# A change to a kernel

A Trainium2 kernel in raw Bass. Each change is traced through the code before it is run; then its result is given, and at the end why.

## The inputs

From the reference program:

~~~python
D_MODEL = 1024
BATCH = 1
SEQ = 512
DEPTH = 1
GRID_W = 64
CTX_LEN = 256
N_Q_HEADS = 8
N_KV_HEADS = 2
HEAD_DIM = 64
GROUP = N_Q_HEADS // N_KV_HEADS
ATTN_DIM = N_Q_HEADS * HEAD_DIM
KV_DIM = N_KV_HEADS * HEAD_DIM
CONV_DIM = D_MODEL - ATTN_DIM
MIX_DIM = ATTN_DIM + CONV_DIM
CONV_K = 3
OFF_K = ATTN_DIM
OFF_V = OFF_K + KV_DIM
OFF_B = OFF_V + KV_DIM
OFF_C = OFF_B + CONV_DIM
OFF_U = OFF_C + CONV_DIM
MIX_IN_DIM = OFF_U + CONV_DIM
D_FF = 2816
N_MOD = 9
ROPE_THETA = 10000.0
Q_BLOCK = 128
ATTN_SCALE = HEAD_DIM ** -0.5
EPS = 1e-6
D_MIX = D_MODEL
RET_HEADS = 4
RET_WIDTH = D_MIX // 2
RET_DK = RET_WIDTH // RET_HEADS
RET_DV = RET_WIDTH // RET_HEADS
GLA_HEADS = 4
GLA_WIDTH = D_MIX - RET_WIDTH
GLA_DV = GLA_WIDTH // GLA_HEADS
GLA_DK = GLA_DV // 2
GLA_RANK = 16
GLA_GATE_NORM = 16.0
CHUNK = 64
ROPE_BASE = 10000.0
N_KEYS = 128
N_EXPERTS = N_KEYS * N_KEYS
PEER_HEADS = 8
PEER_TOPK = 16
PEER_DQ = 256
PEER_BLOCK = 128
N_MOD_2 = 6
IN_COLS = sum(IN_SIZES)
def setup_inputs(seed=0):
    out = dict(first_inputs(seed))
    for name, value in second_inputs(seed + 1).items():
        if name != "x":
            out[name + "_2"] = value
    return out
def setup_inputs(seed=0):
    import zlib
    import numpy as np
    out = dict(_drawn_inputs(seed))
    spreads = {}
    factors = {'norm_ffn1': 4.836,
     'q_norm': 8.0,
     'k_norm': 8.0,
     'attn_out_norm': 3.888,
     'conv_out_norm': 3.896,
     'norm_ffn2': 5.283,
     'norm1_w_2': 5.11,
     'norm2_w_2': 4.561,
     'gla_gk_bias_f_2': 7.121,
     'gla_gk_bias_b_2': 7.716,
     'norm_f_w_2': 2.837}
    for name, (base, spread) in spreads.items():
        noise = np.random.default_rng([zlib.crc32(name.encode()), seed]).standard_normal(out[name].shape)
        drawn = base * np.exp(spread * noise) if base else spread * noise
        out[name] = __import__('jax').numpy.asarray(drawn.astype(out[name].dtype))
    for name, factor in factors.items():
        out[name] = (out[name] * factor).astype(out[name].dtype)
    return out
~~~

## The kernel

This version passes the check below. Parts that the changes do not touch are left out, as marked.

~~~python
from contextlib import ExitStack
import concourse.bass as bass
import numpy as np
from concourse import mybir
F32 = mybir.dt.float32
F32R = mybir.dt.float32r
U32 = mybir.dt.uint32
I32 = mybir.dt.int32
ALU = mybir.AluOpType
ACT = mybir.ActivationFunctionType
AX_X = mybir.AxisListType.X
ds = bass.ds
P = 128
D = 1024
KD = D // P
T = 512
C = 256
TC = T + C
HALF = TC // 2
FF = 2816
FT = FF // P
EPS = 1e-6
W_RING = 4
TILE = KD * P
SLOT = 4096
# ... lines 26 to 41 left out
PEER_H, PEER_K, N_KEYS = 8, 16, 128
SLOTS = PEER_H * PEER_K
N_HEADS = 4 * PEER_H
N_PICKS = N_HEADS * PEER_K
# ... lines 46 to 48 left out
UNIT = {}
_at = 0
for _name, _n in (("tokens", 6), ("ffn1_in", 44), ("ffn1_out", 16), ("q", 4), ("k", 1), ("v", 1), ("gb", 4), ("vT", 1),
                  ("gc", 4), ("u", 4), ("rope_q", 4), ("rope_k", 1), ("kdup", 2), ("scores", 32),
# ... lines 53 to 61 stand in the diff
                       ("mix_in", [UNIT[n] + t for n, m in (("q", 4), ("k", 1), ("v", 1), ("gb", 4), ("gc", 4), ("u", 4)) for t in range(m)]),
                       ("mix_out", [UNIT["mix_out"] + t for t in range(KD)]),
                       ("ffn2_in", [UNIT["ffn2_in"] + f // 2 for f in range(2 * FT)]),
# ... lines 65 to 71 stand in the diff
TILE_FREE = [0] * W_RING + TILE_END[:-W_RING]
for _stage, _behind in (("mix_in", "q"), ("proj", "tokens2")):
    for _s in range(W_RING):
        TILE_FREE[TILE_OF[_stage] + _s] = UNIT[_behind]
ROWS = {}
# ... lines 77 to 85 left out
CONST = {}
# ... lines 87 to 100 left out
def constants():
    t = np.zeros((P, N_CONST), np.float32)
    def put(name, value):
        at, n = CONST[name]
# ... lines 105 to 129 left out
    for name, dim, place in (("pairs", HD, (p % 64) // 2), ("halves", 128, p % 64)):
        n = dim // 4
        inv = (np.float32(10000.0) ** (-np.arange(n, dtype=np.float32) / n)).astype(np.float32)
        ang = np.concatenate([(tok // 64).astype(np.float32)[:, None] * inv,
                              (tok % 64).astype(np.float32)[:, None] * inv], 1).T
        rope += [np.cos(ang)[place], np.sin(ang)[place]]
    dist = np.arange(N_DIST)[None, :] - 384 - p[:, None]
    return {"const": t, "dist": dist.astype(np.float32), "rope": np.concatenate(rope, 1).astype(np.float32)}
def grouped(inputs):
    out = {}
    for name in ("w_ada", "w_mod_2"):
# ... lines 141 to 146 stand in the diff
    with ExitStack() as ctx:
        def sb(name, cols, dt=F32, parts=P):
            return ctx.enter_context(nc.sbuf_tensor(name, [parts, cols], dt))
        def sb_split(name, cols):
            at = -(-nc.sbuf_base // 32) * 32
            return sb(name, cols), nc.alloc_sbuf_tensor_at(name + "_parts", [P, cols], F32R, offset=at)
# ... lines 153 to 156 left out
        acc = pb("acc", [P, 4, 512])
# ... lines 158 to 161 left out
        resid = sb("resid", KD * TC)
        hid, hid_parts = sb_split("hid", 2 * KD * TC)
        wring, wring_parts = sb_split("wring", 2 * SLOT)
        modw = sb("modw", 2 * TILE)
        arena, arena_parts = sb_split("arena", 17148)
# ... lines 167 to 172 left out
        rstd = sb("rstd", TC)
# ... lines 174 to 180 left out
        def c_(name, parts=P):
            at, n = CONST[name]
            return cst[0:parts, at:at + n]
        def v_(name, j=0, n=1):
            at = ROWS[name][0] + j
            return vec[:, at:at + n]
        ident, ones = c_("ident"), c_("ones")
        x_ = resid[:, :].rearrange("p (j t) -> p j t", j=KD)
        lo768 = hid[:, KD * TC:].rearrange("p (j t) -> p j t", j=KD)
        lo512 = hid[:, KD * TC:KD * TC + KD * T].rearrange("p (j t) -> p j t", j=KD)
        Wlo = wring[:, 0:SLOT].rearrange("p (s k n) -> p s k n", s=W_RING, k=KD)
        hi768r, lo768r = (hid_parts[:, KD * TC * i:KD * TC * (i + 1)].rearrange("p (j t) -> p j t", j=KD) for i in range(2))
        hi512r, lo512r = (hid_parts[:, KD * TC * i:KD * TC * i + KD * T].rearrange("p (j t) -> p j t", j=KD) for i in range(2))
        Wlor, Whir = (wring_parts[:, SLOT * i:SLOT * (i + 1)].rearrange("p (s k n) -> p s k n", s=W_RING, k=KD) for i in range(2))
        mix_hir, mixTr, y_hir, yTr = (arena_parts[:, at:at + KD * T].rearrange("p (j t) -> p j t", j=KD) for at in (0, 11272, 4096, 0))
        Wf = wring[:, :].rearrange("p (s n) -> p s n", s=2)[:, :, 0:FT * P].rearrange("p s (f n) -> p s f n", f=FT)
# ... lines 197 to 202 left out
        def ar(at, *shape):
            n = int(np.prod(shape))
            v = arena[:, at:at + n]
            if len(shape) == 2:
                return v.rearrange("p (a b) -> p a b", a=shape[0])
            if len(shape) == 3:
                return v.rearrange("p (a b c) -> p a b c", a=shape[0], b=shape[1])
            return v
        def hi(at, *shape):
            n = int(np.prod(shape))
            v = hid[:, at:at + n]
            if len(shape) == 2:
                return v.rearrange("p (a b) -> p a b", a=shape[0])
            if len(shape) == 3:
                return v.rearrange("p (a b c) -> p a b c", a=shape[0], b=shape[1])
            return v
# ... lines 219 to 234 left out
        lr = modw[0:32, 2 * T:2 * T + TC]
        dist, cos_halves, sin_halves = hi(0, N_DIST), hi(1152, T), hi(1664, T)
        DX, DC = hi(3072, 2, N_DX), hi(4864, 2, N_DC)
        la = hi(6144, 2 * 2, TC).rearrange("p (d a) t -> p d a t", d=2)
        retP = hi(9216, 2, T)
        gG, gE, gkt, gS = ar(6144, 2, TC), ar(7680, 2, TC), ar(9216, 2, T), ar(10240, 2, NCH, P)
# ... lines 241 to 257 stand in the diff
        def pm(at, n):
            return hid[:, 10240 + at:10240 + at + n]
        s_less = pm(256, 256)
        onehot = pm(512, 512)
# ... lines 262 to 271 left out
        w_loaded = [sem(f"w_loaded{i}") for i in range(W_RING)]
        w_high, w_ready = sem("w_high"), sem("w_ready")
        f_loaded = [sem(f"f_loaded{i}") for i in range(2)]
# ... lines 275 to 278 left out
        acc_ready = sem("acc_ready")
        acc_free = [sem(f"acc_free{i}") for i in range(2)]
        rows_zeroed, vec_turned, vec_ready, cond_ready = sem("rows_zeroed"), sem("vec_turned"), sem("vec_ready"), sem("cond_ready")
        sq_ready, sq_used, rstd_ready = sem("sq_ready"), sem("sq_used"), sem("rstd_ready")
        h_scaled, h_ready, x1_ready = sem("h_scaled"), sem("h_ready"), sem("x1_ready")
# ... lines 284 to 296 left out
        rowsrc_ready, tile_read = sem("rowsrc_ready"), sem("tile_read")
        pair_loaded = [sem(f"pair_loaded{i}") for i in range(N_PAIRS)]
# ... lines 299 to 317 left out
        def emptied(eng, u):
            eng.wait_ge(acc_free[u % 2], u // 2 + CREDIT)
        @block.tensor
        def _(pe):
            n = Tally()
            for p in range(2):
                pe.sem_inc(acc_free[p], 1)
            def begin(u):
                pe.wait_ge(acc_free[u % 2], u // 2 + 1)
                return 2 * (u % 2)
            def product(o, w, x, k, last):
                return nc.tensor.matmul(o, w, x, start=(k == 0), stop=(k == last))
            def stat(tiles, t, weights):
                for j in range(tiles):
                    pe.wait_ge(sq_ready, n.sq + 1)
                    if j == 0 and n.job:
                        pe.wait_ge(rstd_ready, n.job)
                    s = n.sq % 2
                    if t == T:
                        mm = product(sums[:, 0, :], weights, sq[:, s, 0:T], j, tiles - 1)
                    else:
                        for hf in range(2):
                            mm = product(sums[:, hf, 0:HALF], weights, sq[:, s, hf * HALF:(hf + 1) * HALF], j, tiles - 1)
                    mm.then_inc(sq_used, 1)
                    n.sq += 1
                n.job += 1
# ... lines 344 to 395 left out
            def ffn_in(name, width, halves, h_before, mods=False):
                units = 2 * halves
                high, low = (hi768r, lo768r) if halves == 2 else (hi512r, lo512r)
                base, s0 = UNIT[name], TILE_OF[name]
                def step(i, blk):
                    for q in range(units):
                        sub, hf = q // halves, q % halves
                        u0 = base + q
                        b = 2 * (u0 % 2)
                        pe.wait_ge(acc_free[u0 % 2], i * halves + (u0 // 2 + 1))
                        for m in range(2):
                            s = s0 + 2 * sub + m
                            if hf == 0:
                                pe.wait_ge(w_ready, i * 4 + (s + 1))
                            for k in range(KD):
                                if isinstance(i, int) and q == 0 and m == 0:
                                    pe.wait_ge(h_ready, h_before + k + 1)
                                at = slice(hf * width, (hf + 1) * width)
                                mm = split_product(acc[:, b + m, 0:width], s % W_RING, k, P, high[:, k, at], low[:, k, at], k == 0, k == KD - 1)
                        mm.then_inc(acc_ready, 1)
                        if mods:
                            mod_later(q % 2, i * 2 + (FIRST_GROUPS + q // 2), blk, i * 64 + 16 * (q + 1), isinstance(i, int) and q == 0, 1 if isinstance(i, int) else 0)
                step(0, 0)
                if mods:
                    for start, stop, blk in ((1, ADA_STEPS, 0), (ADA_STEPS, FT // 2, 1)):
                        with pe.Fori(start, stop) as i:
                            step(i, blk)
                else:
                    with pe.Fori(1, FT // 2) as i:
                        step(i, 0)
            def ffn_out(name, width, halves, ff, uses, mods=False):
                base = UNIT[name]
                def step(i, p):
                    pe.wait_ge(f_loaded[p], i * 32 + (uses * 128 + 32))
                    for hf in range(halves):
                        u0 = base + p * halves + hf
                        b = 2 * (u0 % 2)
                        pe.wait_ge(acc_free[u0 % 2], i * halves + (u0 // 2 + 1))
                        for f in range(FT):
                            mm = product(acc[:, b, 0:width], Wf[:, p, f, :],
                                         ff[:, f, hf * width:(hf + 1) * width], f, FT - 1)
                        mm.then_inc(acc_ready, 1)
                    if mods:
                        mod_later(p, i + OUT_HALVES // 2, 1, i * 32 + 16 * (2 * FT + p + 1), stage=2 if isinstance(i, int) else 0)
                emptied(pe, base - 1)
                emptied(pe, base - 2)
                pairs(pe, 8, step, first=2 * mods)
# ... lines 443 to 446 left out
            def feature_tile(u, s, high, low, width=T, halves=1, cols=P, arriving=None, order=range(KD)):
                b = begin(u)
                pe.wait_ge(w_ready, s + 1)
                for hf in range(halves):
                    for i, k in enumerate(order):
                        if arriving and hf == 0:
                            pe.wait_ge(arriving[0], arriving[1] + i + 1)
                        at = slice(hf * width, (hf + 1) * width)
                        mm = split_product(acc[0:cols, b + hf, 0:width], s % W_RING, k, cols, high[:, k, at], low[:, k, at], i == 0, i == KD - 1)
                mm.then_inc(acc_ready, 1)
# ... lines 457 to 513 left out
            def outputs(h):
# ... lines 515 to 518 left out
                at, kv = 64 * (h % 2), h // 4
# ... lines 520 to 531 left out
            for t in range(KD):
                feature_tile(UNIT["mix_out"] + t, TILE_OF["mix_out"] + t, mix_hir, mixTr,
                             arriving=(y_ready, 0) if t == 0 else None, order=(4, 5, 6, 7, 0, 1, 2, 3))
# ... lines 535 to 565 left out
            for t in range(8):
                src = rq[:, t, :] if t < 4 else rk[:, t - 4, 0:T]
# ... lines 568 to 571 left out
            for u in range(4):
                b = begin(UNIT["decay"] + u)
                at = (u // 2) * 256 + (u % 2) * P
# ... lines 575 to 580 left out
            def ret_scores(u):
                h, r = u // 6, u % 6
                b = begin(UNIT["ret"] + u)
                nc.tensor.matmul(acc[:, b, :], rk[:, h, r * P:(r + 1) * P], rq[:, h, :],
                                 start=True, stop=True).then_inc(acc_ready, 1)
# ... lines 586 to 602 left out
            for d in range(2):
                base = UNIT[f"gla{d}"]
                for pr in range(2):
# ... lines 606 to 610 left out
                    mm.then_inc(acc_ready, 1)
# ... lines 612 to 614 left out
                for pr in range(2):
                    for hh in range(2):
                        h, at = 2 * pr + hh, pr * P + hh * 64
# ... lines 618 to 620 left out
                mm.then_inc(acc_ready, 1)
                for pr in range(2):
                    b = begin(base + 3 + pr)
                    for c in range(NCH):
                        rows = slice(64 * (c % 2), 64 * (c % 2) + 64)
                        for hh in range(2):
                            h, at = 2 * pr + hh, pr * P + hh * 64
# ... lines 628 to 630 left out
                    mm.then_inc(acc_ready, 1)
# ... lines 632 to 643 left out
                for h in range(4):
# ... lines 645 to 648 left out
                    mm.then_inc(acc_ready, 1)
                    if h == 0:
                        pe.wait_ge(gla_states, 12 * (d + 1))
                        emptied(pe, base + 3)
                        emptied(pe, base + 4)
                    else:
                        gla_out(h - 1)
                gla_out(3)
            pe.wait_ge(o_copied, 16)
            for h in range(4):
# ... lines 659 to 689 stand in the diff
                    mm = nc.tensor.transpose(acc[:, b + j // 4, (j % 4) * P:(j % 4 + 1) * P], x_[:, j, t * P:(t + 1) * P], ident)
                mm.then_inc(acc_ready, 1)
            pe.wait_ge(rowsrc_ready, 16)
# ... lines 693 to 699 stand in the diff
            emptied(pe, UNIT["rows"] + 1)
            def weighted(n):
                b, at = 2 * (n // SLOTS % 2), n % SLOTS
                pe.wait_ge(diag_ready, n + 1)
                for hf in range(2):
                    mm = nc.tensor.matmul(acc[:, b + hf, :], diag[n % N_DIAG], pair[n % N_PAIRS][:, D + hf * 512:D + (hf + 1) * 512],
# ... lines 706 to 712 left out
        def _(act):
# ... lines 714 to 718 left out
            def run(o, i, func, **kw):
                return nc.scalar.activation(o, i, func, **kw)
            def unit(u):
                act.wait_ge(acc_ready, u + 1)
                return 2 * (u % 2)
            def wide(b, cols=1024):
                return acc[:, b:b + 2, :].rearrange("p a n -> p (a n)")[:, 0:cols]
            def halves(o):
                return o.rearrange("p (a t) -> p a t", a=2)
            def stat(tiles, t, source, used=0, meanwhile=()):
                for j in range(tiles):
                    if n.sq >= 2:
                        act.wait_ge(sq_used, n.sq - 1)
                    run(sq[:, n.sq % 2, 0:t], source(j), ACT.Square).then_inc(sq_ready, 1)
                    n.sq += 1
                for s in meanwhile:
                    high_part(s)
                act.wait_ge(sq_used, n.sq)
                o, mean = (logs[:, 0:T], sums[:, 0, :]) if t == T else (halves(logs[:, :]), sums[:, :, 0:HALF])
                link(run(o, mean, ACT.Ln, bias=c_("eps")))
                if used:
                    act.wait_ge(normed, used)
                run(rstd[:, 0:t], logs[:, 0:t], ACT.Exp, scale=-0.5).then_inc(rstd_ready, 1)
            def shift(norm, high, low, tile, t, stage):
                act.wait_ge(mods_ready, stage)
# ... lines 744 to 749 left out
            def high_part(s, turn=0):
                act.wait_ge(w_loaded[s % W_RING], turn * 16 + (s // W_RING + 1) * 16)
                cols = 32 if s == TILE_OF["w_out"] - 1 else P
                run(Whir[:, s % W_RING, :, 0:cols], Wlo[:, s % W_RING, :, 0:cols], ACT.Copy).then_inc(w_high, 1)
# ... lines 754 to 757 left out
            def high_of(dst, src, j):
                run(dst[:, j, :], src[:, j, :], ACT.Copy).then_inc(y_high, 1)
# ... lines 760 to 764 left out
            def silus(name, width, halves, mods=False):
                base, s0, units = UNIT[name], TILE_OF[name], 2 * halves
                def step(i, w=None):
                    for q in range(units):
                        u0 = base + q
                        act.wait_ge(acc_ready, i * units + (u0 + 1))
                        run(sg[:, u0 % 2, 0:width], acc[:, 2 * (u0 % 2), 0:width], ACT.Silu).then_inc(silu_ready, 1)
# ... lines 772 to 795 left out
            at, rows = ROWS["conv_w"]
            act.dma_start(rows1[at:at + rows, :], a["conv_w"].rearrange("l k (j q) -> (l k j) q", q=P)).then_inc(vec_loaded, 16)
            for name in ("q_norm", "k_norm"):
                for hf in range(2):
                    at = ROWS[name][0]
# ... lines 801 to 835 left out
            def take(name, t, o, func=ACT.Copy, cols=T):
                u = UNIT[name] + t
                b = unit(u)
                src = acc[:, b, 0:T] if cols == T else acc[:, b:b + 2, 0:HALF]
                run(o, src, func).then_inc(acc_free[u % 2], 1)
# ... lines 841 to 869 left out
            for step in range(32 + 4):
# ... lines 871 to 885 left out
                if step >= 7 and (step - 7) % 4 == 0 or step == 35:
                    h = (step - 7) // 4
                    act.wait_ge(o_ready, h + 1)
                    rows = slice(64 * (h % 2), 64 * (h % 2) + 64)
# ... lines 890 to 949 left out
            for u in range(4):
# ... lines 951 to 955 left out
                run(soft, soft, ACT.Ln, bias=1.0).then_inc(ln_ready, 1)
            for s in range(TILE_OF["w_out"], TILE_OF["w_out"] + W_RING):
                high_part(s)
            def ret_out(h):
                act.wait_ge(o_ready, 8 + 6 * (h + 1))
                run(rq[:, h, :], [misc, mod_ps][h % 2][:, :], ACT.Copy).then_inc(o_copied, 1)
# ... lines 962 to 977 left out
            for d in range(2):
# ... lines 979 to 985 left out
                if d:
                    act.wait_ge(acc_ready, UNIT["gla0"] + 2)
                run(e, g, ACT.Exp, scale=1.0 / GATE_NORM).then_inc(gla_exp, 1)
                act.wait_ge(gla_qk, 6 * d + 4)
                run(e, g, ACT.Exp, scale=-1.0 / GATE_NORM).then_inc(gla_exp, 1)
                act.wait_ge(gla_arg, 2 * d + 2)
                run(gE, gE, ACT.Exp, scale=1.0 / GATE_NORM).then_inc(gla_exp, 1)
                for pr in range(2):
                    u = base + pr
                    b = unit(u)
                    run(gkd_tok[:, :, pr * P:(pr + 1) * P], wide(b, 6 * P).rearrange("p (r n) -> p r n", r=6),
                        ACT.Copy).then_inc(acc_free[u % 2], 1)
            banks = [mod_ps[:, :], misc[:, :], sums[:, 0, :], sums[:, 1, :]]
            for h in range(4):
                act.wait_ge(gla_o, 4 + h + 1)
                run(og[:, h, :], banks[h], ACT.Copy).then_inc(o_copied, 1)
# ... lines 1002 to 1004 left out
            for h in range(4):
# ... lines 1006 to 1008 left out
                stat(1, T, head, 17 + h)
                if h:
                    high_of(y_hir, yT, 4 + h - 1)
            act.wait_ge(normed, 17 + 4)
# ... lines 1013 to 1038 stand in the diff
                act.wait_ge(dots_done, first + BATCH)
                run(p_act[:, part], p_dot[:, part], ACT.Gelu).then_inc(gelu_ready, 1)
                act.wait_ge(weights_ready, first // BATCH + 1)
                for n in range(first, first + BATCH):
                    if n >= N_DIAG:
                        act.wait_ge(up_used, n - N_DIAG + 1)
                    run(diag[n % N_DIAG], ident, ACT.Copy, scale=p_w[:, n % PEER_K:n % PEER_K + 1]).then_inc(diag_ready, 1)
# ... lines 1046 to 1053 stand in the diff
                if i + 2 < N_HEADS:
                    softmax_exp(i + 2)
                expert_weights(i, 3)
                if i % PEER_H == 1 and i > PEER_H:
                    final_std(i // PEER_H - 1)
            final_std(3)
        @block.vector
        def _(dve):
# ... lines 1062 to 1067 left out
            def unit(u):
                dve.wait_ge(acc_ready, u + 1)
                return 2 * (u % 2)
            def free(ins, u):
                ins.then_inc(acc_free[u % 2], 1)
            def wide(b, cols=1024):
                return acc[:, b:b + 2, :].rearrange("p a n -> p (a n)")[:, 0:cols]
            def halves(o):
                return o.rearrange("p (a t) -> p a t", a=2)
            def stat():
                n.job += 1
                dve.wait_ge(rstd_ready, n.job)
            def scale(norm, high, low, part, t, tile):
                kinds = ((0, 0, T), (1, T, TC))[:1 if t == T else 2]
                for j in range(KD + 1):
                    if j < KD:
                        for c, lo, up_to in kinds:
                            ins = V.scalar_tensor_tensor(low[:, j, lo:up_to], x_[:, j, lo:up_to], gain[:, norm, j, c:c + 1], rstd[:, lo:up_to],
                                                         ALU.mult, ALU.mult)
                        ins.then_inc(h_scaled, 1)
                    if j >= 1:
                        dve.wait_ge(h_high, 8 * norm + j)
                        for c, lo, up_to in kinds:
                            ins = V.scalar_tensor_tensor(part[:, j - 1, lo:up_to], low[:, j - 1, lo:up_to],
                                                         mod[:, tile + j - 1, c:c + 1], high[:, j - 1, lo:up_to], ALU.add, ALU.subtract)
                        ins.then_inc(h_ready, 1)
# ... lines 1094 to 1096 left out
            def modulation(stage, first, last, gain_of, half_of):
                dve.wait_ge(mod_turned, last // 4)
# ... lines 1099 to 1101 left out
                for norm, name, tile in gain_of:
                    ins = V.scalar_tensor_tensor(gain[:, norm], mod[:, tile:tile + KD, :], 1.0,
# ... lines 1104 to 1107 left out
                dve.wait_ge(mods_ready, stage)
# ... lines 1109 to 1111 left out
            def swiglu(name, width, sides, done, mods=False):
                units, base = 2 * sides, UNIT[name]
                def step(i):
                    for q in range(units):
                        u0 = base + q
# ... lines 1117 to 1125 left out
            def residual(name, sides, ffn, mods=False):
                base = UNIT[name]
                def step(i, p):
                    for hf in range(sides):
                        u0 = base + p * sides + hf
                        dve.wait_ge(acc_ready, i * 2 * sides + (u0 + 1))
                        at, b = 0, 2 * (u0 % 2)
# ... lines 1133 to 1191 left out
            for t in range(5):
                width, dst = (T, qT[:, t, :]) if t < 4 else (TC, kT)
# ... lines 1194 to 1267 left out
            def take(name, t, o, src):
                u = UNIT[name] + t
                b = unit(u)
                free(V.tensor_copy(o, src(b)), u)
# ... lines 1272 to 1319 left out
            for d in range(2):
# ... lines 1321 to 1345 left out
                for pr in range(2):
                    if d == 0:
                        G4 = chunks(gG[:, pr, 0:T])
                        V.tensor_tensor(chunks(gE[:, pr, 0:T]), G4[:, :, CHUNK - 1:CHUNK].to_broadcast([P, NCH, CHUNK]), G4, ALU.subtract)
                        ins = V.tensor_tensor(gE[:, pr, T:TC], gG[:, pr, TC - 1:TC].to_broadcast([P, C]), gG[:, pr, T:TC], ALU.subtract)
                    else:
                        ins = V.tensor_tensor(gE[:, pr, :], gG[:, pr, :], la[:, d, pr, :], ALU.subtract)
# ... lines 1353 to 1362 left out
                for pr in range(2):
                    u = base + 3 + pr
                    b = unit(u)
                    for i in range(NCH - 1):
                        c = order[i]
                        ins = V.scalar_tensor_tensor(gS[:, pr, order[i + 1], :], gS[:, pr, c, :], gla_decay[:, pr, c:c + 1],
# ... lines 1369 to 1383 left out
                low_of(yTr, yT, y_hir, h, 8 + h + 1)
            for h in range(4):
                head_norm(og[:, h, :], yT[:, 4 + h, :])
                if h:
# ... lines 1388 to 1405 stand in the diff
                at = i % PEER_H * 256 + m * P
                return s_all[:, i // PEER_H, at:at + P]
# ... lines 1408 to 1413 stand in the diff
            def without_best_keys(i):
                tops(i, 1)
                for m in range(2):
# ... lines 1417 to 1454 left out
            def one_hots(i):
                tops(i, 10)
                V.tensor_tensor(pick, cand_no.unsqueeze(2).to_broadcast([P, 32, 16]),
                                c_("iota16").unsqueeze(1).to_broadcast([P, 32, 16]), ALU.is_equal).then_inc(topk_step, 1)
            def picked_keys(i):
                tops(i, 11)
                for m in range(2):
                    half = pick[:, 16 * m:16 * m + 16, :]
                    ins = V.tensor_tensor(half, half, key_no[:, 16 * m:16 * m + 16].unsqueeze(1).to_broadcast([P, 16, 16]), ALU.mult)
# ... lines 1464 to 1489 left out
                picked_keys(i)
                key_numbers(i)
                expert_numbers(i)
# ... lines 1493 to 1498 stand in the diff
            def weights(i, b):
                part = slice(b * BATCH, (b + 1) * BATCH)
                dve.wait_ge(gelu_ready, i * (PEER_K // BATCH) + b + 1)
                V.tensor_tensor(p_w[:, part], p_act[:, part], g_all[:, i * PEER_K + b * BATCH:i * PEER_K + (b + 1) * BATCH],
# ... lines 1503 to 1508 stand in the diff
                dve.wait_ge(tile_read, CREDIT + t + 1)
                link(V.tensor_tensor(res, res, sum_, ALU.add))
                V.scalar_tensor_tensor(sum_, res, 1.0, res, ALU.mult, ALU.mult, accum_out=p_ssq).then_inc(ssq_ready, 1)
                dve.wait_ge(fstd_ready, t + 1)
                link(V.reciprocal(p_rstd, p_std))
                V.scalar_tensor_tensor(res, res, p_rstd, nfrow, ALU.mult, ALU.mult).then_inc(fin_ready, 1)
            def head(i):
# ... lines 1516 to 1560 left out
                if more:
                    expert_numbers(j)
                dot(i, 14)
                if more:
# ... lines 1565 to 1578 stand in the diff
                    finish(i // PEER_H - 1)
            finish(3)
        @block.gpsimd
        def _(pool):
            def low_part(s, turn=0):
                pool.wait_ge(w_high, turn * W_RING + (s + 1))
                p, cols = s % W_RING, 32 if s == TILE_OF["w_out"] - 1 else P
                nc.gpsimd.tensor_tensor(Wlor[:, p, :, 0:cols], Wlo[:, p, :, 0:cols], Whir[:, p, :, 0:cols],
                                        ALU.subtract).then_inc(w_ready, 1)
            rounds = (TILE_OF["w_out"] - 1) // W_RING
# ... lines 1589 to 1595 stand in the diff
                    pool.wait_ge(idx_ready, n // PEER_K + 1)
                if n >= N_PAIRS:
                    pool.wait_ge(up_used, n - N_PAIRS + 1)
# ... lines 1599 to 1625 stand in the diff
                    for f in range(2):
# ... lines 1627 to 1633 stand in the diff
            def ffn_out(name, w, units):
                def step(i, p):
                    it = i * 2 + p
                    if isinstance(i, int):
                        sp.wait_ge(acc_ready, UNIT[name])
                    else:
# ... lines 1640 to 1646 stand in the diff
            for r in range(2):
                sp.dma_start(tok[:, 4 + r, :], a["ctx"][0][r * P:(r + 1) * P, :]).then_inc(tok_loaded, 16)
            for name in ("c", "c_ctx", "norm_ffn1", "norm_mix", "attn_out_norm", "conv_out_norm", "norm_ffn2",
                         "final_norm", "c_2", "c_ctx_2", "norm1_w_2", "norm2_w_2", "norm_f_w_2",
                         "gla_gk_bias_f_2", "gla_gk_bias_b_2"):
                at, rows = ROWS[name]
                sp.dma_start(rows1[at:at + rows, :], flat(a[name]).rearrange("(r q) -> r q", q=P)).then_inc(vec_loaded, 16)
# ... lines 1654 to 1680 stand in the diff
            sp.wait_ge(out_stored, 4 * 16)
def kernel(**inputs):
    import concourse.bacc as bacc
# ... lines 1684 to 1690 stand in the diff
        arrays[f"in_{name}"] = value
        aps[name] = nc.dram_tensor(f"in_{name}", value.shape, mybir.dt.from_np(value.dtype), kind="ExternalInput").ap()
    out = nc.dram_tensor("out", (1, T, D), F32, kind="ExternalOutput").ap()
    build(nc, aps, out)
    result = run_bass_kernel_spmd(nc, [arrays], core_ids=[0])
    return result.results[0]["out"]
~~~

## The check

Each version is built for the chip and then run in the instruction-level simulator with its race detector on. The run must end, and the outputs must be finite and agree with the reference within bounds. A version can fail by a data race, a semaphore race, a deadlock, NaN or inf, wrong values, a read of memory that it has not written, or a refusal by the build. The simulator fills memory that was never written with NaN and refuses most reads of bytes that still belong to an earlier tile. The race detector takes semaphore waits and drains, with what follows from them, as order. Queue order serves between TensorE's matmuls and transposes, except in the row-tile case below; on another engine it does not order a compute instruction's write after an earlier compute instruction's read, whatever the distance. It also counts as data races, when nothing orders them, two engines on one PSUM bank and 32-partition quadrant, reads included; two matmuls from different row tiles of one tiling mode into one bank and quadrant; and two Pool instructions in which different Q7 cores both read or both write the same 16 partitions, the cores being counted from each operand's start partition. A wait on an engine's compute instruction covers its earlier compute instructions. Most reads of SBUF or PSUM bytes last written under another tensor's name are refused, padding included.

## Change 1, to the kernel above

~~~diff
--- before.py
+++ after.py
@@ -53,9 +53,13 @@
                   ("mix_out", 8), ("ffn2_in", 22), ("ffn2_out", 8), ("tokens2", 2), ("rq", 4), ("rk", 4),
                   ("rv", 8), ("rg", 4), ("gq", 2), ("gk", 2), ("gv", 8), ("gg", 4), ("lr", 1),
                   ("rope_r", 8), ("decay", 4), ("ret", 24), ("gla0", 9), ("gla1", 9), ("w_out", 8),
-                  ("peer_q", 16), ("keys", 2), ("peer_s", 8), ("xb", 4), ("xtok", 4), ("rows", 2)):
+                  ("keys", 2), ("query0", 2), ("peer_s0", 1), ("xb0", 1), ("query2", 2),
+                  *((name, 1) for h in range(1, 7) for name in (f"query{2 * h + 2}", f"peer_s{h}", f"query{2 * h + 3}")),
+                  ("peer_s7", 1), ("xb1", 3), ("xtok", 4), ("rows", 2)):
     UNIT[_name] = _at
     _at += _n
+QUERY_UNIT = [UNIT["query0"], UNIT["query0"] + 1, UNIT["query2"], UNIT["query2"] + 1] + [UNIT[f"query{t}"] for t in range(4, 2 * PEER_H)]
+XB_UNIT = [UNIT["xb0"], UNIT["xb1"], UNIT["xb1"] + 1, UNIT["xb1"] + 2]
 BY_FEATURE, BY_TOKEN = (0, 1, 3, 5), (2, 4, 6, 7)
 TILE_OF, TILE_END = {}, []
 for _stage, _units in (("ffn1_in", [UNIT["ffn1_in"] + f // 2 * 2 + 1 for f in range(2 * FT)]),
@@ -65,7 +69,7 @@
                        ("proj", [UNIT[n] + t for n, m in (("rq", range(4)), ("rk", range(4)), ("rv", BY_FEATURE), ("rg", range(4)), ("gq", range(2)),
                                                           ("gk", range(2)), ("gv", BY_FEATURE), ("gg", range(4)), ("lr", range(1))) for t in m]),
                        ("w_out", [UNIT["w_out"] + t for t in range(KD)]),
-                       ("peer_q", [UNIT["peer_q"] + t for t in range(2 * PEER_H)])):
+                       ("peer_q", QUERY_UNIT)):
     TILE_OF[_stage] = len(TILE_END)
     TILE_END += [u + 1 for u in _units]
 N_TILES = len(TILE_END)
@@ -141,6 +145,15 @@
         w = np.asarray(inputs[name])
         out[name] = w.reshape(KD, P, -1, MOD_COLS).transpose(2, 1, 0, 3).reshape(-1, P, KD * MOD_COLS)
     return out
+BY_TILE = ("w_ffn1_in", "w_mix_in", "w_mix_out", "w_ffn2_in", "w_in_2", "w_out_2", "peer_w_q_2", "w_ffn1_out", "w_ffn2_out")
+def by_tile(inputs):
+    laid = {}
+    for name in BY_TILE:
+        w = np.asarray(inputs[name])[0]
+        rows, cols = w.shape
+        w = np.pad(w, ((0, 0), (0, -cols % P)))
+        laid[name] = w.reshape(rows // P, P, -1, P).transpose(2, 1, 0, 3).reshape(-1, P, rows)
+    return laid
 def expert_rows(inputs):
     return np.concatenate([np.asarray(inputs["peer_down_2"])[0], np.asarray(inputs["peer_up_2"])[0]], 1)
 def build(nc, a, out):
@@ -241,17 +254,18 @@
         gla_decay = dec[:, 48:64].rearrange("p (a c) -> p a c", a=2)
         gkd, gkd_tok, gqz, gP = hi(0, 2, TC), hi(1536, 6, 256), hi(3072, 4, T), hi(5120, 2, T)
         og = hi(10240, 4, T)
-        pq, s_all, xb = ar(0, 16, T), ar(8192, 4, 2048), ar(0, 4, D)
-        pair = ([wring[:, 2 * D * i:2 * D * (i + 1)] for i in range(4)] + [arena[:, 4096 + 2 * D * i:4096 + 2 * D * (i + 1)] for i in range(2)]
-                + [modw[:, 0:2 * D]] + [hid[:, 4096 + 2 * D * i:4096 + 2 * D * (i + 1)] for i in range(3)]
-                + [resid[:, 2 * D * i:2 * D * (i + 1)] for i in range(1, 3)])
-        N_PAIRS, PAIRS_BEFORE_ROWS = len(pair), 7
+        s_all, xb = ar(8192, 4, 2048), ar(0, 4, D)
+        pq = [x_[:, 2 * i:2 * i + 2, T:TC] for i in range(4)]
+        pair = ([arena[:, 4096:6144], arena[:, 6144:8192], hid[:, 4096:6144],
+                 wring[:, 0:2048], wring[:, 4096:6144], wring[:, 2048:4096], wring[:, 6144:8192],
+                 modw[:, 0:2048], hid[:, 6144:8192], hid[:, 8192:10240], resid[:, 2048:4096], resid[:, 4096:6144]])
+        N_PAIRS = len(pair)
         knat, kTr = hi(4096, 16, P), modw[:, 0:2048].rearrange("p (a n) -> p a n", a=16)
         xtok = hi(0, 4, D)
-        rowsrc = hi(4096, 16, P)
         diag = ([squares[:, 1024 + P * i:1024 + P * (i + 1)] for i in range(4)] + [modrows[:, P * i:P * (i + 1)] for i in range(4)]
                 + [tmp[:, P * i:P * (i + 1)] for i in range(4)])
         N_DIAG = len(diag)
+        rowsrc = diag + [rstd[:, P * i:P * (i + 1)] for i in range(4)]
         g2row, nfrow = resid[:, 0:D], resid[:, D:2 * D]
         idx_all = squares[:, 0:512].bitcast(U32)
         g_all = squares[:, 512:1024]
@@ -659,31 +673,47 @@
                 stat(1, T, c_("mean128"))
             for t in range(KD):
                 feature_tile(UNIT["w_out"] + t, TILE_OF["w_out"] + t, y_hir, yTr, arriving=(y_ready, 8) if t == 0 else None)
-            stat(KD, T, c_("mean1024"))
-            for t in range(2 * PEER_H):
-                feature_tile(UNIT["peer_q"] + t, TILE_OF["peer_q"] + t, hi512r, lo512r, arriving=(h_ready, 32) if t == 0 else None)
             pe.wait_ge(keys_loaded, 32)
             for g in range(2):
                 b = begin(UNIT["keys"] + g)
                 for j in range(8):
                     mm = nc.tensor.transpose(acc[:, b + j // 4, (j % 4) * P:(j % 4 + 1) * P], knat[:, 8 * g + j, :], ident)
                 mm.then_inc(acc_ready, 1)
-            emptied(pe, UNIT["keys"])
-            emptied(pe, UNIT["keys"] + 1)
-            for u in range(8):
-                b = begin(UNIT["peer_s"] + u)
-                for j in range(8):
-                    a8 = 8 * (u % 2) + j
-                    mm = nc.tensor.matmul(acc[:, b + j // 4, (j % 4) * P:(j % 4 + 1) * P],
-                                          pq[:, a8, (u // 2) * P:(u // 2 + 1) * P], kTr[:, a8, :], start=True, stop=True)
+            stat(KD, T, c_("mean1024"))
+            def query(t):
+                feature_tile(QUERY_UNIT[t], TILE_OF["peer_q"] + t, hi512r, lo512r, arriving=(h_ready, 32) if t == 0 else None)
+            def peer_scores(h):
+                emptied(pe, QUERY_UNIT[2 * h])
+                emptied(pe, QUERY_UNIT[2 * h + 1])
+                b = begin(UNIT[f"peer_s{h}"])
+                for t in range(4):
+                    for m in range(2):
+                        a8, at = 2 * h + m, 2 * t + m
+                        mm = nc.tensor.matmul(acc[:, b + at // 4, (at % 4) * P:(at % 4 + 1) * P],
+                                              pq[a8 % 4][:, t // 2, (t % 2) * P:(t % 2 + 1) * P], kTr[:, a8, :], start=True, stop=True)
                 mm.then_inc(acc_ready, 1)
-            for t in range(4):
-                b = begin(UNIT["xb"] + t)
+            def tokens_of_h(t):
+                b = begin(XB_UNIT[t])
                 for j in range(KD):
                     for part in (hi512r, lo512r):
                         mm = nc.tensor.matmul(acc[:, b + j // 4, (j % 4) * P:(j % 4 + 1) * P], part[:, j, t * P:(t + 1) * P].bitcast(F32), ident,
                                               start=part is hi512r, stop=part is lo512r)
                 mm.then_inc(acc_ready, 1)
+            query(0)
+            query(1)
+            emptied(pe, UNIT["keys"])
+            emptied(pe, UNIT["keys"] + 1)
+            peer_scores(0)
+            tokens_of_h(0)
+            query(2)
+            query(3)
+            for h in range(1, 7):
+                query(2 * h + 2)
+                peer_scores(h)
+                query(2 * h + 3)
+            peer_scores(7)
+            for t in range(1, 4):
+                tokens_of_h(t)
             for t in range(4):
                 b = begin(UNIT["xtok"] + t)
                 for j in range(KD):
@@ -693,7 +723,7 @@
             for w in range(2):
                 b = begin(UNIT["rows"] + w)
                 for j in range(KD):
-                    mm = nc.tensor.matmul(acc[:, b + j // 4, (j % 4) * P:(j % 4 + 1) * P], rowsrc[:, (w * KD + j), :],
+                    mm = nc.tensor.matmul(acc[:, b + j // 4, (j % 4) * P:(j % 4 + 1) * P], rowsrc[w * KD + j],
                                           ident, start=True, stop=True)
                 mm.then_inc(acc_ready, 1)
             emptied(pe, UNIT["rows"])
@@ -1013,26 +1043,40 @@
             high_of(y_hir, yT, 7)
             behind("w_out")
             shift(4, hi512r, lo512, ADA_TILES + 3 * KD, T, 3)
-            for t in range(16):
-                if t % 2 == 0:
-                    take("peer_q", t, pq[:, t, :])
+            def query(t):
+                u = QUERY_UNIT[t]
+                b = unit(u)
+                run(pq[t % 4], acc[:, b, :].rearrange("p (a n) -> p a n", a=2), ACT.Copy).then_inc(acc_free[u % 2], 1)
                 ahead(TILE_OF["peer_q"] + t)
-            for u0 in range(8):
-                u = UNIT["peer_s"] + u0
+            def peer_scores(h):
+                u = UNIT[f"peer_s{h}"]
                 b = unit(u)
-                run(s_all[:, u0 // 2, 1024 * (u0 % 2):1024 * (u0 % 2) + 1024], wide(b), ACT.Copy).then_inc(acc_free[u % 2], 1)
-            for name, dst in (("xb", xb), ("xtok", xtok)):
-                for t in range(4):
-                    u = UNIT[name] + t
-                    b = unit(u)
-                    run(dst[:, t, :], wide(b), ACT.Copy).then_inc(acc_free[u % 2], 1)
-            for w, dst in enumerate((g2row, nfrow)):
-                u = UNIT["rows"] + w
+                run(s_all[:, :, h * 256:(h + 1) * 256], wide(b).rearrange("p (t n) -> p t n", t=4), ACT.Copy).then_inc(acc_free[u % 2], 1)
+            def take_wide(u, dst):
                 b = unit(u)
                 run(dst, wide(b), ACT.Copy).then_inc(acc_free[u % 2], 1)
             def softmax_exp(i):
                 act.wait_ge(top_ready, i + 1)
                 run(p_exp, p_top, ACT.Exp, bias=p_neg, accum_out=p_sum).then_inc(p_exp_ready, 1)
+            query(0)
+            query(1)
+            peer_scores(0)
+            take_wide(XB_UNIT[0], xb[:, 0, :])
+            query(2)
+            query(3)
+            for h in range(1, 7):
+                query(2 * h + 2)
+                peer_scores(h)
+                query(2 * h + 3)
+                if h % 2 == 1 and h < 4:
+                    softmax_exp(h // 2)
+            peer_scores(7)
+            for t in range(1, 4):
+                take_wide(XB_UNIT[t], xb[:, t, :])
+            for t in range(4):
+                take_wide(UNIT["xtok"] + t, xtok[:, t, :])
+            take_wide(UNIT["rows"], g2row)
+            take_wide(UNIT["rows"] + 1, nfrow)
             def expert_weights(i, b):
                 part = slice(b * BATCH, (b + 1) * BATCH)
                 first = i * PEER_K + b * BATCH
@@ -1046,8 +1090,6 @@
             def final_std(t):
                 act.wait_ge(ssq_ready, t + 1)
                 run(p_std, p_ssq, ACT.Sqrt, scale=1.0 / D, bias=c_("eps")).then_inc(fstd_ready, 1)
-            softmax_exp(0)
-            softmax_exp(1)
             for i in range(N_HEADS):
                 for b in range(3):
                     expert_weights(i, b)
@@ -1388,18 +1430,14 @@
                     low_of(yTr, yT, y_hir, 4 + h - 1, 12 + h)
             low_of(yTr, yT, y_hir, 7, 16)
             gated_residual("w_out", ADA_TILES + 2 * KD)
+            for g in range(2):
+                take("keys", g, kTr[:, 8 * g:8 * g + 8, :], lambda b: wide(b).rearrange("p (j n) -> p j n", j=8))
             stat()
             scale(4, hi512r, lo512, lo512r, T, ADA_TILES + 3 * KD)
-            for t in range(1, 16, 2):
-                take("peer_q", t, pq[:, t, :], lambda b: acc[:, b, :])
-            for g in range(2):
-                take("keys", g, kTr[:, 8 * g:8 * g + 8, :], lambda b: wide(b).rearrange("p (j n) -> p j n", j=8))
-            for g in range(2):
-                emptied(dve, UNIT["keys"] + g)
             for w in range(2):
                 for j in range(KD):
                     col = mod[:, ADA_TILES + 5 * KD + j, 0:1] if w == 0 else v_("norm_f_w_2", j)
-                    V.tensor_scalar(rowsrc[:, w * KD + j, :], ones, col, None, ALU.mult).then_inc(rowsrc_ready, 1)
+                    V.tensor_scalar(rowsrc[w * KD + j], ones, col, None, ALU.mult).then_inc(rowsrc_ready, 1)
             def tops(i, part):
                 dve.wait_ge(topk_step, i * SEARCH_PARTS + part)
             def side(i, m):
@@ -1408,6 +1446,8 @@
             def side_less(m):
                 return s_less[:, m * P:(m + 1) * P]
             def best_keys(i):
+                if i < PEER_H:
+                    emptied(dve, UNIT[f"peer_s{i}"])
                 for m in range(2):
                     ins = V.max(key_top[:, 16 * m:16 * m + 8], side(i, m))
                 ins.then_inc(topk_step, 1)
@@ -1493,6 +1533,8 @@
             def dot(i, s):
                 n = i * PEER_K + s
                 rows = pair[n % N_PAIRS][:, 0:D]
+                if n % SLOTS == 0:
+                    emptied(dve, XB_UNIT[i // PEER_H])
                 dve.wait_ge(pair_loaded[n % N_PAIRS], 16 * (n // N_PAIRS + 1))
                 V.scalar_tensor_tensor(rows, rows, 1.0, xb[:, i // PEER_H, :], ALU.mult, ALU.mult,
                                        accum_out=p_dot[:, s:s + 1]).then_inc(dots_done, 1)
@@ -1503,6 +1545,9 @@
                                 ALU.mult).then_inc(weights_ready, 1)
             def finish(t):
                 sum_, res = xb[:, t, :], xtok[:, t, :]
+                emptied(dve, UNIT["xtok"] + t)
+                for w in range(2):
+                    emptied(dve, UNIT["rows"] + w)
                 dve.wait_ge(up_used, (t + 1) * SLOTS)
                 V.tensor_tensor(sum_, acc[:, 2 * (t % 2):2 * (t % 2) + 2, :].rearrange("p a n -> p (a n)"), g2row,
                                 ALU.mult).then_inc(tile_read, 1)
@@ -1565,14 +1610,10 @@
                     softmax(j)
                 dot(i, 15)
                 weights(i, 3)
-            emptied(dve, UNIT["peer_s"])
-            emptied(dve, UNIT["peer_s"] + 1)
             first_search(0)
             softmax(0)
             first_search(1)
             softmax(1)
-            for w in range(2):
-                emptied(dve, UNIT["rows"] + w)
             for i in range(N_HEADS):
                 head(i)
                 if i % PEER_H == 1 and i > PEER_H:
@@ -1589,7 +1630,7 @@
             with pool.Fori(0, rounds) as turn:
                 for s in range(W_RING):
                     low_part(s, turn)
-            for s in range(rounds * W_RING, N_TILES):
+            for s in range(rounds * W_RING, N_TILES - KD):
                 low_part(s)
             def gather(n):
                 if n % PEER_K == 0:
@@ -1599,27 +1640,37 @@
                 nc.gpsimd.indirect_dma_start(pair[n % N_PAIRS], None, a["peer_rows"],
                                              bass.IndirectOffsetOnAxis(ap=idx_all[:, n:n + 1], axis=0)
                                              ).then_inc(pair_loaded[n % N_PAIRS], 16)
-            for n in range(N_PICKS):
-                if n == 4:
-                    pool.wait_ge(acc_ready, UNIT["peer_s"] + 8)
-                if n == PAIRS_BEFORE_ROWS:
-                    pool.wait_ge(acc_ready, UNIT["rows"] + 2)
+            for n in range(3):
+                gather(n)
+            for s in range(N_TILES - KD, N_TILES):
+                low_part(s)
+            for n in range(3, N_PICKS):
+                if n == 3:
+                    pool.wait_ge(acc_ready, QUERY_UNIT[13] + 1)
+                if n == 5:
+                    pool.wait_ge(acc_ready, QUERY_UNIT[15] + 1)
+                if n == 7:
+                    pool.wait_ge(acc_ready, UNIT["peer_s7"] + 1)
+                if n == 8:
+                    pool.wait_ge(acc_ready, XB_UNIT[3] + 1)
+                if n == 10:
+                    pool.wait_ge(acc_ready, UNIT["xtok"] + 4)
                 gather(n)
         @block.sync
         def _(sp):
             sp.sem_inc(tile_read, CREDIT)
             def features(w):
                 return w.rearrange("(k p) n -> p k n", p=P)
-            def tile_load(s, w, col, cols=P, free=None):
+            def tile_load(s, w, tile, cols=P, free=None):
                 if free is None:
                     free = TILE_FREE[s]
                 if not isinstance(free, int) or free > 0:
                     sp.wait_ge(acc_ready, free)
-                sp.dma_start(Wlo[:, s % W_RING, :, 0:cols], features(w)[:, :, ds(col, cols)]).then_inc(w_loaded[s % W_RING], 16)
-            def stage_load(stage, w):
-                n = w.shape[1]
-                for col in range(0, n, P):
-                    tile_load(TILE_OF[stage] + col // P, w, col, min(P, n - col))
+                src = w[ds(tile, 1), :, :].rearrange("t p (k n) -> (t p) k n", n=P)
+                sp.dma_start(Wlo[:, s % W_RING, :, 0:cols], src[:, :, 0:cols]).then_inc(w_loaded[s % W_RING], 16)
+            def stage_load(stage, w, last=P):
+                for t in range(w.shape[0]):
+                    tile_load(TILE_OF[stage] + t, w, t, P if t < w.shape[0] - 1 else last)
             def ffn_in(name, w, halves):
                 s0 = TILE_OF[name]
                 def step(i):
@@ -1627,7 +1678,7 @@
                         for m in range(2):
                             s = s0 + 2 * f + m
                             free = TILE_FREE[s] if isinstance(i, int) else i * 2 * halves + (UNIT[name] + (f - 1) * halves)
-                            tile_load(s, w, i * 256 + (f * P + m * FF), free=free)
+                            tile_load(s, w, i * 2 + (f + m * FT), free=free)
                 step(0)
                 with sp.Fori(1, FT // 2) as i:
                     step(i)
@@ -1640,7 +1691,8 @@
                         sp.wait_ge(acc_ready, it * units + (UNIT[name] - units))
                     for m in range(2):
                         f = slice(11 * m, 11 * m + 11)
-                        sp.dma_start(Wf[:, p, f, :], w.rearrange("(f p) n -> p f n", p=P)[:, f, ds(it * P, P)]).then_inc(f_loaded[p], 16)
+                        src = w[ds(it, 1), :, :].rearrange("t p (f n) -> (t p) f n", n=P)
+                        sp.dma_start(Wf[:, p, f, :], src[:, f, :]).then_inc(f_loaded[p], 16)
                 pairs(sp, 8, step, first=2)
             for r in range(4):
                 sp.dma_start(tok[:, r, :], a["x"][0][r * P:(r + 1) * P, :]).then_inc(tok_loaded, 16)
@@ -1654,27 +1706,27 @@
             for half in range(FIRST_HALVES):
                 sp.dma_start(Mfirst[half], a["w_ada"][half // 2].rearrange("p (h k n) -> p h k n", h=2, k=4)[:, half % 2, :, :]
                              ).then_inc(first_loaded[half], 16)
-            ffn_in("ffn1_in", a["w_ffn1_in"][0], 2)
-            ffn_out("ffn1_out", a["w_ffn1_out"][0], 2)
-            stage_load("mix_in", a["w_mix_in"][0])
+            ffn_in("ffn1_in", a["w_ffn1_in"], 2)
+            ffn_out("ffn1_out", a["w_ffn1_out"], 2)
+            stage_load("mix_in", a["w_mix_in"])
             sp.wait_ge(acc_ready, UNIT["rope_q"])
             sp.dma_start(hid[:, 0:2 * T], a["rope"][:, 0:2 * T]).then_inc(pairs_loaded, 16)
-            stage_load("mix_out", a["w_mix_out"][0])
+            stage_load("mix_out", a["w_mix_out"])
             sp.wait_ge(acc_ready, UNIT["ffn2_in"])
             for r in range(2):
                 sp.dma_start(tok2[:, r, :], a["ctx_2"][0][r * P:(r + 1) * P, :]).then_inc(tok2_loaded, 16)
-            ffn_in("ffn2_in", a["w_ffn2_in"][0], 1)
-            ffn_out("ffn2_out", a["w_ffn2_out"][0], 1)
-            stage_load("proj", a["w_in_2"][0])
+            ffn_in("ffn2_in", a["w_ffn2_in"], 1)
+            ffn_out("ffn2_out", a["w_ffn2_out"], 1)
+            stage_load("proj", a["w_in_2"], 32)
             sp.wait_ge(acc_ready, UNIT["rope_r"])
             sp.dma_start(hid[:, 1152:1152 + 2 * T], a["rope"][:, 2 * T:4 * T]).then_inc(halves_loaded, 16)
             sp.dma_start(dist, a["dist"]).then_inc(dist_loaded, 16)
-            stage_load("w_out", a["w_out_2"][0])
+            stage_load("w_out", a["w_out_2"])
             sp.wait_ge(acc_ready, UNIT["w_out"] + 1)
             for m, name in enumerate(("peer_k1_2", "peer_k2_2")):
                 sp.dma_start(knat.rearrange("p (h m) n -> p h m n", m=2)[:, :, m, :],
                              a[name][0].rearrange("h n d -> n h d")).then_inc(keys_loaded, 16)
-            stage_load("peer_q", a["peer_w_q_2"][0])
+            stage_load("peer_q", a["peer_w_q_2"])
             for t in range(4):
                 sp.wait_ge(fin_ready, t + 1)
                 sp.dma_start(out[0][t * P:(t + 1) * P, :], xtok[:, t, :]).then_inc(out_stored, 16)
@@ -1684,7 +1736,7 @@
     from concourse.bass_utils import run_bass_kernel_spmd
     nc = bacc.Bacc("TRN2", target_bir_lowering=False, num_devices=1)
     arrays, aps = {}, {}
-    for name, value in {**inputs, **constants(), **grouped(inputs), "peer_rows": expert_rows(inputs)}.items():
+    for name, value in {**inputs, **constants(), **grouped(inputs), **by_tile(inputs), "peer_rows": expert_rows(inputs)}.items():
         if name in ("peer_down_2", "peer_up_2"):
             continue
         value = np.ascontiguousarray(value)
~~~

### Trace

1. Hunks in order.
- UNIT: peer_q, peer_s and xb become keys, query*, peer_s*, xb0, xb1; QUERY_UNIT and XB_UNIT are added.
- TILE_END: peer_q ends follow QUERY_UNIT.
- `by_tile`: host relayout of nine weights.
- Views: `pq` moves to context columns of resid, `pair` is reordered, `rowsrc` moves to diag plus rstd.
- PE: keys first, then queries, scores and xb interleaved; rows read the new `rowsrc`.
- ACT: same interleave; softmax_exp(0) and (1) move inside the loop.
- DVE: key takes move before `stat()`; rowsrc writes change; `emptied` waits move into best_keys, dot and finish.
- Pool: the last eight low_parts come after gathers 0 to 2; gather waits change.
- SP: tile loads index the relaid weights. `kernel` adds by_tile.

2. Unit numbers. tokens starts at 0 and the sums give w_out 255..262, keys 263 and 264, query0 and query1 265 and 266, peer_s0 267, xb0 268, query2 and query3 269 and 270. Then come query4 271, peer_s1 272, query5 273, and so on to query12 283, peer_s5 284, query13 285, query14 286, peer_s6 287, query15 288, peer_s7 289, xb1 290..292, xtok 293..296, rows 297 and 298. The old total was also 299, so the parity of rows against `weighted` is kept. PE issues exactly this order, and ACT's loop matches it. All units from 265 on are freed once, by ACT; keys are freed by DVE.

3. Do scores read the right queries? For h=1, `peer_scores(1)` waits for units 269 and 270, and a8=2,3 picks pq[2], pq[3]. For h=6 it waits for 283 and 285 and reads pq[0], pq[1]. Token tile t is `[:, t // 2, (t % 2) * P ...]` of a (2,256) view, which is tokens 128t on. Output column is 256t+128m across two banks, and ACT copies (t, 256) into s_all at h*256, which `side` reads. The values agree.

4. Can ACT overwrite pq too soon? query(4) writes pq[0], read by unit 267; ACT passed `unit(267)` earlier. query(6) writes pq[2], read by unit 272, also passed. The last, query(15), writes pq[3], read by peer_s5 at 284. Every reuse is closed by the unit wait. The pq columns in resid overlap g2row, nfrow and pairs 10 and 11; g2row waits for rows and gather 10 waits for acc_ready 297, past unit 289.

5. rowsrc. Its last four tiles overwrite rstd[0:512], which DVE read in scale(4), and DVE order does not cover write-after-read. The last scaled read increments h_scaled at j=7; ACT's shift feeds h_high, and DVE waits for `8 * norm + j` at j=8. The shift's own wait on h_scaled is in lines left out, though the h_high handoff depends on it. The sq bytes under diag were read by PE before `sq_used`, then rstd_ready. ACT's first diag write follows `take_wide(UNIT["rows"] + 1, nfrow)`, whose wait follows the PE reads of rowsrc.

6. Does the Pool delay deadlock? Gather 0 needs idx_ready 1, which needs peer_s0, which needs queries 0 and 1. `range(rounds * W_RING, N_TILES - KD)` leaves out only peer_q tiles 8..15, so query0..7 can run. softmax_exp(0), after query5, needs first_search(0); softmax_exp(1), after query9's own `query(2 * h + 2)`/`query(2 * h + 3)` pair at h=3, needs search 1, which needs peer_s1. query8 and query9 need low_parts behind gather 2, and that needs only idx_ready 1. No cycle is visible.

7. Relayout. `reshape(rows // P, P, -1, P).transpose(2, 1, 0, 3)` gives (tile, p, k, n), and SP reads it as p, (k n). ffn_in uses tile 2i+f+22m, equal to column 256i+128f+2816m. w_in_2 is padded and its last tile loads 32 columns. Shapes hold.

8. Gathers against earlier contents. Gather 0 and 1 write arena 4096:8192 (y_hir, read by w_out) and gather 2 writes knat. idx_ready comes from DVE after it waited for units 262 and 264, so these are ordered.

9. Gather 3 writes `wring[:, 0:2048]`. `Wlo` is `wring[:, 0:SLOT]` split into four slots of 1024, and Wlor covers the same bytes: the gather takes slots 0 and 1. The only new wait is `acc_ready, QUERY_UNIT[13] + 1`, that is 286, met when query13 ends. Which tiles last use slots 0 and 1? Tile counts: ffn1_in 44, mix_in 18, mix_out 8, ffn2_in 44, proj 29 (4+4+4+4+2+2+4+4+1), w_out 8, peer_q 16. TILE_OF is 44, 62, 70, 114, 143, 151, and N_TILES is 167. As a cross check, tile 142 is the 32-column one that `TILE_OF["w_out"] - 1` names.

10. `s % W_RING` for peer_q: query12 is tile 163, slot 3; query13 is 164, slot 0; query14 is 165, slot 1; query15 is 166, slot 2. The wait would fit a ring in which queries 12 and 13 sat in slots 0 and 1, but 167 is not a multiple of 4. query14, unit 286, reads Wlor slot 1 at wring 1024:2048, and its completion raises acc_ready to 287.

11. Does anything else order gather 3 behind query14? Pool runs low_part(166) first, but that waits only for ACT's high part of tile 166, whose load needs query11's unit. low_part(165) comes before query14's reads, which is the wrong direction. idx_ready 1 is long past, and up_used is not asked for n below 12. So at acc_ready 286 the gather may issue just as PE starts query14's matmuls on slot 1. Gather 4, `wring[:, 4096:6144]`, does the same to Whir slots 0 and 1, with no further wait.

12. The rest. Gather 5 and 6 cover slots 2 and 3 behind query15, which is sufficient. Gather 7 covers kTr behind peer_s7, gathers 8 and 9 the low h parts behind XB_UNIT[3]; all are ordered.

13. Weighing: the PE read of slot 1 in query14 and the indirect DMA writes of gathers 3 and 4 have no ordering on any schedule. Possible corrupted queries, or a read under the other tensor's name, would follow from the same overlap. The forecast is that the race detector reports a data race on wring first.

Verdict before the run: it fails with a data race (chance of passing: 5 in 100).

### Result

The version failed with a data race.

~~~text
RaceCondition: Single-core race (core 0)
WRITE(wring) without proper synchronization with prior op READ(wring_parts_50) which is PE instruction #7223, but this WRITE is only synchronized with PE instructions through #7220. The current op is SDMA packets on SWDGE queue 0 (qPoolDynamic) engines 0,1,2,3,4,5,6,7,8,9,10,11,12,13,14,15 (#3 on engine 0).
Prior Instruction I-5341 :  PE Matmult out=[dt.float32@acc_set:[[2048, 128], [1, 512]]] in=[dt.float32r@hid_parts_49_set:[[12288, 128], [1, 512]], dt.float32r@wring_parts_50_set+1024:[[8192, 128], [1, 128]]] start_tensor_calc=False stop_tensor_calc=False tile_size=(128, 128) tile_position=(0, 0) 
Current Instruction I-14197 :  PL DMACopy out=[dt.float32@wring_set:[[8192, 128], [1, 2048]]] in=[dt.float32@in_peer_rows_set:[[2048, 16384], [1, 2048]], dt.uint32@squares_set+3:[[1536, 128], [1, 1]], R[Pool_last_index_14195]] queue=qPoolDynamic mode=Copy oob_is_err=True cce_op=AluOpType.bypass single_packet=False ant_dge_precooked=False  update:S[pair_loaded3]+=16
~~~

## Trying a fix

Steps 9 to 11 found this fault. The message's WRITE(wring), columns 0:2048 with `pair_loaded3`, is gather 3; its READ(wring_parts_50) at offset 1024 is query14 reading slot 1. The repair needs `QUERY_UNIT[14] + 1`, which also protects gather 4.

~~~diff
--- before.py
+++ after.py
@@ -1647,5 +1647,5 @@
             for n in range(3, N_PICKS):
                 if n == 3:
-                    pool.wait_ge(acc_ready, QUERY_UNIT[13] + 1)
+                    pool.wait_ge(acc_ready, QUERY_UNIT[14] + 1)
                 if n == 5:
                     pool.wait_ge(acc_ready, QUERY_UNIT[15] + 1)
~~~

Query14 is unit 286, so the wait becomes 287 and follows the last reads of slots 0 and 1 in both halves of `wring`. Gathers 5 and 6 already wait for query15. No deadlock appears: all eight late `low_part` calls precede this wait, and query14 needs no result of gather 3. What remains is a second fault behind the first, in the moved `rowsrc`, `pq` or gather buffers, whose other users are partly left out. Chance of passing: 83 in 100.

The patched version passed the check.

The run confirms the forecast: the race is gone and no second fault shows in the simulator; the patched version was not run on a chip. The patch cures the fault, at gather 4 as well as gather 3. It gives up the overlap of gather 3, and of gather 4 behind it on Pool, with query14's matmuls. The early gathers 0 to 2 stay, and no other place needs mending.

## Why change 1 failed

Ring storage may be given to another tensor after the last read of each slot that the new write spans. In the kernel before the change even gather 0 waited for `idx_ready`, which follows score units issued after all sixteen queries, so no gather could meet a query's weights.

The rule is the check's on data races. A chip is exposed too: by the Trainium skill's "DMA: Bandwidth & Descriptors", SDMA engines do not wait on semaphores themselves; the wait is made by the issuing sequencer, and Pool's wait for 286 lets gather 3 go before query14 has finished reading its weights. Wrong queries are possible; the failing version was not run on a chip.

The trace in hindsight. Steps 9 to 11 decided it, and they hold. The run of the patched version bears them out.

Step 5 rested in part on left-out lines for the `h_scaled` wait before the `rstd` tiles are overwritten. The patched version keeps that code and passes the check, which settles that doubt for the simulator, along with the deadlock question of step 6 and the relayout of step 7.

The gather 4 overlap of step 11 is a second place of the same fault; the message does not report it, and the same wait closes it.

To carry over. When a prefetch into ring storage is moved ahead of the ring's last users, compute each last user's slot from its global tile index modulo the ring size, and check that the wait covers every slot the write spans.
